# A change to a kernel

A Trainium2 kernel in Tile. Each change is traced through the code before it is run; then its result is given, and at the end why.

## The inputs

From the reference program:

~~~python
D_MODEL = 2048
BATCH = 1
SEQ = 256
DEPTH = 2
N_EVEN = (DEPTH + 1) // 2
N_ODD = DEPTH // 2
SB_HEADS = 8
SB_HEAD_DIM = 128
SB_WIDTH = SB_HEADS * SB_HEAD_DIM
SB_BLOCK = 128
GLA_HEADS = 8
GLA_DK = 64
GLA_DV = 128
GLA_K_WIDTH = GLA_HEADS * GLA_DK
GLA_V_WIDTH = GLA_HEADS * GLA_DV
GLA_GATE_RANK = 16
GLA_GATE_TAU = 16.0
GLA_CHUNK = 64
IN_SPLITS = [SB_WIDTH, 2 * SB_WIDTH, 3 * SB_WIDTH,
             3 * SB_WIDTH + GLA_K_WIDTH,
             3 * SB_WIDTH + 2 * GLA_K_WIDTH,
             3 * SB_WIDTH + 2 * GLA_K_WIDTH + GLA_V_WIDTH,
             3 * SB_WIDTH + 2 * GLA_K_WIDTH + 2 * GLA_V_WIDTH]
IN_WIDTH = 3 * SB_WIDTH + 2 * GLA_K_WIDTH + 2 * GLA_V_WIDTH + GLA_GATE_RANK
MIX_WIDTH = SB_WIDTH + GLA_V_WIDTH
S5_GROUP = 16
S5_GROUPS = D_MODEL // S5_GROUP
S5_STATE = 64
S5_DT_MIN = 1e-3
S5_DT_MAX = 1e-1
D_FF = ((8 * D_MODEL + 3 * 256 - 1) // (3 * 256)) * 256
NORM_EPS = 1e-6
kernel_name = "hybrid_stickbreak_gla_s5_trunk"
~~~

The reference program's inputs, by name, type and shape:

~~~text
x: float32 [1, 256, 2048]
norm_gains: float32 [2, 4, 2048]
w_in: float32 [1, 2048, 6160]
w_gate_up: float32 [1, 16, 512]
b_gate: float32 [1, 512]
gla_norm_gain: float32 [1, 1024]
w_out: float32 [1, 2048, 2048]
s5_lambda_re: float32 [1, 128, 64]
s5_lambda_im: float32 [1, 128, 64]
s5_log_step: float32 [1, 128]
s5_b_re: float32 [1, 128, 64, 16]
s5_b_im: float32 [1, 128, 64, 16]
s5_c_re: float32 [1, 128, 16, 64]
s5_c_im: float32 [1, 128, 16, 64]
s5_d: float32 [1, 2048]
w_glu: float32 [1, 2048, 4096]
w_ffn_in: float32 [2, 2048, 11264]
w_ffn_out: float32 [2, 5632, 2048]
~~~

## The kernel

This version passes the check below. Parts that the changes do not touch are left out, as marked.

~~~python
from contextlib import ExitStack
import numpy as np
import concourse.bass as bass
import concourse.tile as tile
from concourse import mybir
F32 = mybir.dt.float32
F32R = mybir.dt.float32r
I32 = mybir.dt.int32
AF = mybir.ActivationFunctionType
ALU = mybir.AluOpType
AX = mybir.AxisListType
PSUM = bass.MemoryType.PSUM
DRAM = bass.MemoryType.DRAM
D = 2048
KT = 16
DFF = 5632
EPS = 1e-6
EXPSET = "natural_log_exp_and_others"
def constants():
    i = np.arange(128)
    s, t = i[:, None], i[None, :]
    cols = [s == t, s >= t, s < t, np.ones((128, 128)), s < t]
    cols.append(s < 64)
    cols.append(s >= 64)
    cols.append(s % 16 == np.arange(16)[None, :])
    lev = [(s // (2 * b) == t // (2 * b)) & (s % (2 * b) < b) & (t % (2 * b) >= b) for b in (64, 32, 16, 8, 4, 2, 1)]
    return {"consts": np.concatenate([np.asarray(c, np.float32) for c in cols], axis=1),
            "masks": np.concatenate([np.asarray(c, np.float32) for c in lev], axis=1)}
C_ID, C_TRI, C_SB, C_ONE, C_PAR = 0, 128, 256, 384, 640
C_M16 = C_PAR + 2
C_W = C_M16 + 16
LOG2E = 1.4426950408889634
LN2 = (0.693145751953125, 1.4286068203094172e-06)
HALFPI = (1.5703125, 4.837512969970703125e-4, 7.549789954891882e-8)
MAGIC = 12582912.0
class Eng:
    def __init__(self, real, least, fixed, per):
        self.real, self.least, self.fixed, self.per, self.ns = real, least, fixed, per, 0.0
    def __getattr__(self, name):
        f = getattr(self.real, name)
        def call(*a, **k):
            out = a[0] if a else k.get("out")
            if hasattr(out, "shape") and name != "dma_start":
                self.ns += max(self.least, self.fixed + self.per * float(np.prod(out.shape[1:])))
            return f(*a, **k)
        return call
class Core:
    def __init__(self, nc):
        self.vector = Eng(nc.vector, 120.0, 70.0, 1.05)
        self.scalar = Eng(nc.scalar, 200.0, 200.0, 0.84)
        self.tensor, self.gpsimd, self.sync = nc.tensor, nc.gpsimd, nc.sync
class Stream:
    def __init__(self, nc, pool, raw_bufs, part_bufs):
        self.nc, self.pool = nc, pool
        self.raw_bufs, self.part_bufs = raw_bufs, part_bufs
        self.plan, self.loaded, self.split, self.used = [], [], [], 0
        self.limit, self.loans, self.lent = None, [], 0
        self.extra = []
        self.raw, self.free = set(), 0
    def add(self, w, k0, n0, kts):
        for c in range(0, kts, 4):
            self.plan.append((w, k0 + c * 128, n0))
    def buffer(self, name):
        return self.pool.tile([128, 4, 512], F32, tag="wraw", name=name, bufs=self.raw_bufs)
    def load(self):
        i = len(self.loaded)
        w, k, n = self.plan[i]
        t = self.buffer(f"wraw{i}")
        for c in ((0, 4),) if i else ((0, 2), (2, 4)):
            a, b = c
            self.nc.sync.dma_start(t[:, a:b], w[k + a * 128:k + b * 128, n:n + 512].rearrange("(c p) n -> p c n", p=128))
        self.loaded.append(t)
    def part(self, tag, name, dt=F32R):
        return self.pool.tile([128, 2, 512], dt, tag=tag, name=name, bufs=self.part_bufs)
    def convert(self, to=None):
# ... lines 76 to 80 left out
        if c in self.raw:
            self.split.append((raw, None))
            return
        hi, lo = to or (self.part("whi", f"whi{u}"), self.part("wlo", f"wlo{u}"))
        self.nc.scalar.copy(hi, raw)
        self.nc.vector.tensor_sub(lo, raw, hi.bitcast(F32))
        self.split.append((hi, lo))
        if half:
            self.reload()
    def fill(self, upto):
        upto = min(upto, 2 * len(self.plan))
        while len(self.split) < upto:
            self.convert()
    def fill_extra(self):
        if self.extra and len(self.split) // 2 < len(self.loaded):
            self.convert(self.extra.pop(0))
            return 1
        return 0
    def reload(self):
        end = len(self.plan) if self.limit is None else self.limit
        while True:
            while (self.used if self.free in self.raw else len(self.split)) >= 2 * self.free + 2:
                self.free += 1
            room = self.free + self.raw_bufs
            if len(self.loaded) < min(end, room):
                self.load()
            elif self.loans and len(self.loaded) == end and end + self.lent < room:
                self.loans.pop(0)()
                self.lent += 1
            else:
                break
    def next(self, ahead):
        self.fill(self.used + ahead)
        got, self.split[self.used] = self.split[self.used], None
        self.used += 1
        return got
class Kern:
    def __init__(self, tc, io):
        self.tc, self.nc, self.io = tc, Core(tc.nc), io
        self.bg, self.urgent, self.rest = [], [], []
        self.tail = None
    budget = 500.0
    ahead = 3
    def pump(self):
        v, a = self.nc.vector, self.nc.scalar
        v0, a0 = v.ns, a.ns
        self.step()
        for _ in range(len(self.bg)):
            g = self.bg.pop(0)
            more = True
            while more:
                if v.ns - v0 > self.budget or a.ns - a0 > self.budget:
                    self.bg.insert(0, g)
                    return
# ... lines 135 to 138 left out
            if g is not None:
                self.bg.append(g)
    def step(self):
        self.urgent = [g for g in self.urgent if next(g, self) is not self]
    def products(self, ps, acts, tb, u, part):
        hi, lo = part
        mm = self.nc.tensor.matmul
        if lo is None:
            for kk in range(2):
                k = 2 * u + kk
                mm(ps, lhsT=self.whole[k][:, tb * 128:(tb + 1) * 128], rhs=hi[:, kk, :], start=(k == 0), stop=(k == len(acts) - 1))
            return
        for kk in range(2):
            k = 2 * u + kk
            xh, xl = (a[:, tb * 128:(tb + 1) * 128] for a in acts[k])
            mm(ps, lhsT=xh, rhs=hi[:, kk, :], start=(k == 0), stop=False)
            mm(ps, lhsT=xh, rhs=lo[:, kk, :], start=False, stop=False)
            mm(ps, lhsT=xl, rhs=hi[:, kk, :], start=False, stop=(k == len(acts) - 1))
    def linear(self, blocks, acts, evac, opening=None, mid=None, hooks=None, spare=None):
        nc, ws = self.nc, self.ws
        units = len(acts) // 2
        G = 4
        for bi, nb in enumerate(blocks):
            closing = mid is not None and bi == len(blocks) - 1
            pt = self.plin([128, 2, 512])
            ps = [pt[:, 0, :], self.pbig([128, 512]) if closing else pt[:, 1, :]]
            def mm(tb, uu, part):
                self.products(ps[tb], acts, tb, uu, part)
            given = 0
            if closing and spare:
                ws.extra += spare()
            u = opening(mm) if bi == 0 and opening else 0
            end = units - G if closing else units
            while u < end:
                if bi == 0 and hooks and u in hooks:
                    hooks[u]()
                ws.reload()
                p = ws.next(self.ahead)
                mm(0, u, p)
                mm(1, u, p)
                if bi == 0 and hooks and u + 0.5 in hooks:
                    hooks[u + 0.5]()
                u += 1
                if closing and ws.extra:
                    ws.fill(ws.used + 4 + given)
                    given += ws.fill_extra()
                if u < units:
                    self.pump()
            if closing:
                ws.reload()
                parts = [ws.next(G - j) for j in range(G)]
                nc.scalar.preload_act_table(AF.Sqrt)
                for j in range(G):
                    mm(0, u + j, parts[j])
                if ws.limit is None:
                    ws.fill(ws.used + max(1, given))
                evac(nb, 0, ps[0])
                for j in range(G - 1):
                    mm(1, u + j, parts[j])
                mid()
                mm(1, units - 1, parts[-1])
                self.tail = lambda: evac(nb, 1, ps[1])
            else:
                evac(nb, 0, ps[0])
                evac(nb, 1, ps[1])
                self.pump()
    def pairwise(self, blocks, acts, evac, hooks):
# ... lines 206 to 208 left out
        for c in range(0, units, 2):
            for nb, p in zip(blocks, pt):
# ... lines 211 to 220 left out
                if c + 2 == units:
                    for tb in range(2):
                        evac(nb, tb, p[:, tb, :])
                    self.pump()
    def uid(self):
        self._n = getattr(self, "_n", 0) + 1
        return self._n
    def rstds(self, sums, width=D, between=None):
        nc = self.nc
        vs = [self.pool.tile([128, 4], F32, tag="rs", name=f"rs{self.uid()}", bufs=6) for _ in sums]
        cols = [[v[:, i:i + 1] for i in range(4)] for v in vs]
        for ss, (s, q, r, t) in zip(sums, cols):
            nc.vector.tensor_reduce(s, ss, axis=AX.X, op=ALU.add)
        for s, q, r, t in cols:
            nc.scalar.activation(q, s, AF.Sqrt, scale=1.0 / width, bias=self.eps)
        for s, q, r, t in cols:
            nc.vector.tensor_scalar(t, s, 1.0 / width, EPS, op0=ALU.mult, op1=ALU.add)
        if between:
            between()
        for s, q, r, t in cols:
            nc.vector.reciprocal(r, q)
        for s, q, r, t in cols:
            nc.vector.scalar_tensor_tensor(t, r, t, r, op0=ALU.mult, op1=ALU.mult)
        for s, q, r, t in cols:
            nc.vector.tensor_scalar(t, t, -0.5, 1.5, op0=ALU.mult, op1=ALU.add)
        for s, q, r, t in cols:
            nc.vector.tensor_mul(r, r, t)
        return [r for s, q, r, t in cols]
    def split_to(self, hi, lo, src, scale=None):
        nc = self.nc
        if scale is None:
            nc.scalar.copy(hi, src)
            nc.vector.tensor_sub(lo, src, hi.bitcast(F32))
        else:
            nc.scalar.activation(hi, src, AF.Identity, scale=scale)
            nc.vector.scalar_tensor_tensor(lo, src, scale, hi.bitcast(F32), op0=ALU.mult, op1=ALU.subtract)
    def new_x(self):
        self.xh = self.pool.tile([128, 16, 256], F32R, tag="XH", name=f"xh{self.uid()}")
        self.xl = self.pool.tile([128, 16, 256], F32R, tag="XL", name=f"xl{self.uid()}")
    def gcol(self, layer, n):
        return (layer * 4 + n) * 16
    def turn(self, tb, k4, gcol):
        p = self.pbig([128, 4, 128])
        for j in range(4):
            k = 4 * k4 + j
            self.nc.tensor.transpose(p[:, j, :], self.h[tb][:, k * 128:(k + 1) * 128], self.ident)
        self.turned(p, 4 * k4, slice(tb * 128, (tb + 1) * 128), gcol)
    def turned(self, p, k0, tok, gcol):
        nc = self.nc
        g = [self.gT[:, gcol + k0 + j:gcol + k0 + j + 1] for j in range(4)]
        for j in range(4):
            nc.scalar.activation(self.xh[:, k0 + j, tok], p[:, j, :], AF.Identity, scale=g[j])
        for j in range(4):
            hi = self.xh[:, k0 + j, tok]
            nc.vector.scalar_tensor_tensor(self.xl[:, k0 + j, tok], p[:, j, :], g[j], hi.bitcast(F32), op0=ALU.mult, op1=ALU.subtract)
    def plin(self, shape):
        return self.psum.tile(shape, F32, tag="lin", name=f"lin{self.uid()}", bufs=2)
    def pbig(self, shape):
        return self.psum.tile(shape, F32, tag="big", name=f"big{self.uid()}", bufs=2)
    def post(self, layer, which, final=False, hold=()):
        nc, pool = self.nc, self.pool
        gb = pool.tile([128, D], F32, tag="T8", name=f"gb{self.uid()}", bufs=3)
        nc.gpsimd.dma_start(gb, self.io["norm_gains"][layer, which:which + 1, :].to_broadcast([128, D]))
        yg = [pool.tile([128, D], F32, tag="T8", name=f"yg{self.uid()}", bufs=3) for _ in range(2)]
        ss = [pool.tile([128, 4], F32, tag="ss", name=f"ss{self.uid()}", bufs=4) for _ in range(2)]
        self.hss = [pool.tile([128, 4], F32, tag="hss", name=f"hss{self.uid()}", bufs=4) for _ in range(2)]
        def evac(nb, tb, ps):
            c = slice(nb * 512, (nb + 1) * 512)
            junk = self.junk()
            nc.scalar.activation(junk, ps, AF.Square, accum_out=ss[tb][:, nb:nb + 1])
            nc.vector.tensor_mul(yg[tb][:, c], ps, gb[:, c])
            if nb == 3 and tb == 0:
                close(0)
        def close(tb, r=None, blocks=range(4)):
            if r is None:
                (r,) = self.rstds([ss[tb]])
            def update(nb):
                c = slice(nb * 512, (nb + 1) * 512)
                h, y = self.h[tb][:, c], self.last.get((tb, nb), yg[tb][:, c])
                if final and tb == 0 and nb == 3:
                    nc.scalar.activation(y, y, AF.Identity, scale=r)
                    nc.gpsimd.tensor_add(h, y, h)
                else:
                    nc.vector.scalar_tensor_tensor(h, y, r, h, op0=ALU.mult, op1=ALU.add)
                if final:
                    nc.sync.dma_start(self.io["out"][0, tb * 128:(tb + 1) * 128, c], self.h[tb][:, c])
            for nb in blocks:
                if tb == 0 and nb in hold:
                    self.rest.append(lambda nb=nb: update(nb))
                else:
                    update(nb)
        self.last = {}
        self.close, self.yss = close, ss
        return evac, close, yg, gb, ss
    def junk(self):
        return self.pool.tile([128, 512], F32, tag="junk", name=f"junk{self.uid()}", bufs=1)
    def squares(self, tb, blocks=range(4)):
        for nb in blocks:
            self.nc.scalar.activation(self.junk(), self.h[tb][:, nb * 512:(nb + 1) * 512], AF.Square, accum_out=self.hss[tb][:, nb:nb + 1])
    def plan(self):
        io, ws = self.io, self.ws
        w = io["w_in"][0]
        for n0 in self.IN_ORDER:
            ws.add(w, 0, n0, 16)
        for k in (1024, 1536, 0, 512):
            for nb in range(2):
                ws.add(io["w_out"][0], k, nb * 512, 4)
        for nb in range(2, 4):
            ws.add(io["w_out"][0], 1024, nb * 512, 8)
            ws.add(io["w_out"][0], 0, nb * 512, 8)
        self.plan_ffn(0)
        self.glu_chunk = len(ws.plan)
        ws.raw = set(range(self.glu_chunk, self.glu_chunk + 4))
        for k in range(0, D, 512):
            for n0 in (D, 0):
                ws.add(io["w_glu"][0], k, n0, 4)
        for j in range(1, 4):
            ws.add(io["w_glu"][0], 0, D + j * 512, 16)
            ws.add(io["w_glu"][0], 0, j * 512, 16)
        self.plan_ffn(1)
    PARTS = ((0, 4), (4, 8), (8, 11))
    def plan_ffn(self, layer):
        io, ws = self.io, self.ws
        for a, b in self.PARTS:
            for j in range(a, b):
                ws.add(io["w_ffn_in"][layer], 0, j * 512, 16)
                ws.add(io["w_ffn_in"][layer], 0, DFF + j * 512, 16)
            for nb in range(4):
                ws.add(io["w_ffn_out"][layer], a * 512, nb * 512, (b - a) * 4)
    def ffn(self, layer, final, mid, enter):
        nc, tc = self.nc, self.tc
        with ExitStack() as stack:
            fp = ah = al = None
            rs, at = [None, None], {}
            gcol = self.gcol(layer, 2)
            def opening(mm):
                nonlocal fp, ah, al
                ws = self.ws
                parts = [ws.next(2)]
                self.tail()
                self.turn(0, 1, gcol)
                mm(0, 0, parts[0])
                parts.append(ws.next(2))
                mm(0, 1, parts[1])
                self.close(1, *self.rstds([self.yss[1]], between=lambda: ws.fill(ws.used + 2)))
                for j in (2, 3):
                    parts.append(ws.next(1))
                    mm(0, j, parts[j])
                self.turn(1, 0, gcol)
                self.turn(1, 1, gcol)
                for j in range(4):
                    mm(1, j, parts[j])
                    self.turn(j % 2, 2 + j // 2, gcol)
                    ws.fill(ws.used + (j > 0))
                enter()
                fp = stack.enter_context(tc.tile_pool(name=f"ffn{layer}", bufs=1))
                ah = fp.tile([128, 16, 256], F32R, tag="ah", name=f"ah{layer}")
                al = fp.tile([128, 16, 256], F32R, tag="al", name=f"al{layer}")
                return 4
            def stats():
                rs[:] = self.rstds(self.hss)
            def turn_a(a, k):
                yield
                p = self.pbig([128, 2, 4, 128])
                for tb in range(2):
                    for i in range(4):
                        nc.tensor.transpose(p[:, tb, i, :], a[:, tb, i * 128:(i + 1) * 128], self.ident)
                yield
                hi, lo = (t[:, k:k + 4, :].rearrange("p k (b t) -> p b k t", b=2) for t in (ah, al))
                self.split_to(hi, lo, p)
            for part, (a0, a1) in enumerate(self.PARTS):
                def evac_in(nb, tb, ps, a0=a0):
                    j, w = nb
                    if w == 0:
                        if tb == 0:
                            while self.urgent:
                                self.step()
                            at[0] = fp.tile([128, 2, 512], F32, tag="a", name=f"a{self.uid()}", bufs=1)
                        nc.scalar.activation(at[0][:, tb, :], ps, AF.Silu, scale=rs[tb])
                        return
                    a = at[0][:, tb, :]
                    nc.vector.scalar_tensor_tensor(a, ps, rs[tb], a, op0=ALU.mult, op1=ALU.mult)
                    if tb == 1:
                        self.urgent.append(turn_a(at[0], 4 * (j - a0)))
                self.linear([(j, w) for j in range(a0, a1) for w in range(2)], self.acts_x(), evac_in,
                            opening=opening if part == 0 else None, hooks={4.5: lambda: self.squares(0), 5.5: lambda: self.squares(1), 6.5: stats} if part == 0 else None)
                acts = [(ah[:, k, :], al[:, k, :]) for k in range(4 * (a1 - a0))]
                if part == 2:
                    self.got["in"] = True
                    if layer == 0:
                        self.ws.limit = self.glu_chunk
                if part == 0:
                    evac, close, yg, gb, ss = self.post(layer, 3, final, (2,) if final else ())
                    self.yg = yg
                def evac_out(nb, tb, ps, part=part):
                    y = yg[tb][:, nb * 512:(nb + 1) * 512]
                    if part == 0:
                        nc.scalar.copy(y, ps)
                        return
                    nc.vector.tensor_add(y, ps, y)
                    if part == 2:
                        nc.scalar.activation(self.junk(), y, AF.Square, accum_out=ss[tb][:, nb:nb + 1])
                        while self.rest:
                            self.rest.pop(0)()
                        z = y
                        if nb == 3 and not (final and tb == 0):
                            z = self.last[tb, nb] = ps
                        gain = lambda: nc.vector.tensor_mul(z, y, gb[:, nb * 512:(nb + 1) * 512])
                        if final and nb == 3 and tb == 1:
                            self.rest.append(gain)
                        else:
                            gain()
                        if nb == 3 and tb == 0:
                            close(0)
                self.linear(range(4), acts, evac_out, mid=mid if part == 2 else None)
    def build(self):
        nc, tc, io = self.nc, self.tc, self.io
        with tc.tile_pool(name="main", bufs=1) as pool, \
                tc.tile_pool(name="psum", bufs=2, space=PSUM) as psum, \
                tc.tile_pool(name="dram", bufs=1, space=DRAM) as dram, \
                tc.manual_schedule():
            self.pool, self.psum, self.dram = pool, psum, dram
            self.start()
            self.pools = ExitStack()
            self.layer0()
            def enter():
                self.pools.close()
                self.sp = self.pools.enter_context(tc.tile_pool(name="s5a", bufs=1))
                self.got = {}
                self.budget = 700.0
                self.bg.append(self.s5_prep())
            self.ffn(0, False, lambda: self.squares(0, (0, 1)), enter)
            assert not self.bg
            self.ahead = 3
            self.layer1()
            self.ffn(1, True, lambda: None, self.pools.close)
            self.tail()
            self.close(1, *self.rstds([self.yss[1]], between=self.rest.pop()))
    def start(self):
        nc, io, pool = self.nc, self.io, self.pool
        self.eps = pool.tile([128, 1], F32, name="eps")
        nc.vector.memset(self.eps, EPS)
        self.ws = Stream(nc, pool, 3, 5)
        self.plan()
        self.sel = pool.tile([128, C_W - C_PAR], F32, name="sel")
        ident = self.ident = pool.tile([128, 128], F32, name="ident")
        g = self.junk()[:, 0:128]
        nc.sync.dma_start(ident, io["consts"][:, C_ID:C_ID + 128])
        self.h = [pool.tile([128, D], F32, name=f"h{tb}") for tb in range(2)]
        for nb in range(4):
            for tb in range(2):
                nc.sync.dma_start(self.h[tb][:, nb * 512:(nb + 1) * 512], io["x"][0, tb * 128:(tb + 1) * 128, nb * 512:(nb + 1) * 512])
            if nb == 0:
                nc.sync.dma_start(g, io["norm_gains"].rearrange("l n (k p) -> (l n k) p", p=128))
            if nb < 3:
                self.ws.load()
        nc.sync.dma_start(self.sel, io["consts"][:, C_PAR:])
        self.gT = pool.tile([128, 128], F32, name="gT")
        self.gains = g
        self.new_x()
        self.hss = [pool.tile([128, 4], F32, tag="hss", name=f"hss_{tb}", bufs=4) for tb in range(2)]
    IN_ORDER = (3072, 3584, 4096, 4608, 5120, 5632, 0, 1024, 2048, 512, 1536, 2560)
    def t4(self, shape, what, dt=F32):
        return self.mp.tile(shape, dt, tag="T4", name=f"{what}{self.uid()}", bufs=6)
    def layer0(self):
        nc, tc, pool, io = self.nc, self.tc, self.pool, self.io
        nc.scalar.preload_act_table(AF.Sqrt)
        mp = self.pools.enter_context(tc.tile_pool(name="mix0", bufs=1))
        self.mp = mp
        self.cst = mp.tile([128, C_PAR - C_TRI], F32, name="cst")
        nc.sync.dma_start(self.cst, io["consts"][:, C_TRI:C_PAR])
        self.ones = self.cst[:, C_ONE - C_TRI:C_ONE - C_TRI + 128]
        self.og = mp.tile([128, 2, 8, 256], F32R, name="og")
        self.S = mp.tile([128, 3, 8, 128], F32, tag="S", name="S")
        self.qd = [mp.tile([128, 4, 2, 128], F32, name=f"qd{i}") for i in range(2)]
        for t in self.qd:
            nc.gpsimd.memset(t, 0.0)
        self.os = None
        self.got = {}
        rs, sc = [None, None], [None, None]
        def turn4(k4):
            p = self.pbig([128, 4, 256])
            for j in range(4):
                for tb in range(2):
                    k = 4 * k4 + j
                    nc.tensor.transpose(p[:, j, tb * 128:(tb + 1) * 128], self.h[tb][:, k * 128:(k + 1) * 128], self.ident)
            if k4 == 0:
                q = self.pbig([128, 128])
                nc.tensor.transpose(q, self.gains, self.ident)
                nc.vector.tensor_copy(self.gT, q)
                self.ws.fill(1)
            self.turned(p, 4 * k4, slice(0, 256), 0)
        def stats():
            rs[:] = self.rstds(self.hss)
            for t in range(2):
                s = mp.tile([128, 2], F32, name=f"sc{t}")
                nc.vector.tensor_scalar_mul(s[:, 0:1], rs[t], 64 ** -0.5)
                nc.vector.tensor_scalar_mul(s[:, 1:2], rs[t], 128 ** -0.5)
                sc[t] = s
            nc.scalar.preload_act_table_set(EXPSET)
        def evac(n0, tb, ps):
            scale = rs[tb]
            if n0 in (3072,):
                scale = sc[tb][:, 0:1]
            elif n0 in (0, 512):
                scale = sc[tb][:, 1:2]
            if n0 in (5120, 5632):
                return self.gla_gate(n0, tb, ps, scale)
            if n0 in (4096, 4608):
                dst = self.gv[:, tb, n0 - 4096:n0 - 3584]
            else:
                if tb == 0:
                    self.got["open"] = self.t4([128, 2, 512], f"tok{n0}_")
                dst = self.got["open"][:, tb, :]
            nc.scalar.activation(dst, ps, AF.Identity, scale=scale)
            if tb == 1:
                self.got[n0] = self.got.get("open")
        self.gv = pool.tile([128, 2, 1024], F32, tag="T8", name="gv", bufs=3)
        self.sr = pool.tile([128, 2, 1024], F32, tag="T8", name="sr", bufs=3)
        self.bg += [self.gla(rs), self.gla_levels(), self.sb_group(0), self.sb_group(1)]
        self.linear(self.IN_ORDER, self.acts_x(), evac, hooks={0: lambda: turn4(0), 1: lambda: turn4(1), 3: lambda: turn4(2), 5: lambda: turn4(3),
                                                                   4.5: lambda: self.squares(0), 5.5: lambda: self.squares(1), 6.5: stats})
        evac, close, yg, gb, ss = self.post(0, 1)
        self.run_until("gla")
        while self.os is None:
            self.pump()
        acts = [(o[:, 0, k, :], o[:, 1, k, :]) for o in (self.og, self.os) for k in range(8)]
        self.pairwise(range(2), acts, evac, {8: lambda: self.run_until("sb0"), 12: lambda: self.run_until("sb1")})
        self.ahead = 4
        self.linear(range(2, 4), acts, evac, mid=lambda: self.turn(0, 0, self.gcol(0, 2)),
                    spare=lambda: [[self.t4([128, 2, 512], "hl", F32R) for _ in range(2)] for _ in range(3)])
    def acts_x(self):
        return [(self.xh[:, k, :], self.xl[:, k, :]) for k in range(16)]
    def run_until(self, key):
        while key not in self.got:
            assert self.bg
            self.pump()
    def need(self, *keys):
        while not all(k in self.got for k in keys):
            yield
    def feat(self, src, dst):
        yield
        nc = self.nc
        p = self.pbig([128, 2, 4, 128])
        for tb in range(2):
            for j in range(4):
                nc.tensor.transpose(p[:, tb, j, :], src[:, tb, j * 128:(j + 1) * 128], self.ident)
        yield
        nc.vector.tensor_copy(dst.rearrange("p k (b t) -> p b k t", b=2), p)
    def softplus_neg_abs(self, dst, src):
        nc = self.nc
        nc.scalar.activation(dst, src, AF.Abs)
        nc.scalar.activation(dst, dst, AF.Exp, scale=-1.0)
        nc.scalar.activation(dst, dst, AF.Ln, bias=1.0)
    def gla_gate(self, n0, tb, ps, rs):
        nc = self.nc
        n = n0 - 5120
        if "grow" not in self.got:
            g = self.got["grow"] = self.t4([128, 1024], "grow")
            nc.gpsimd.dma_start(g, self.io["gla_norm_gain"].to_broadcast([128, 1024]))
        x = self.sr[:, tb, n:n + 512]
        nc.scalar.activation(x, ps, AF.Silu, scale=rs)
        nc.vector.tensor_mul(x, x, self.got["grow"][:, n:n + 512])
        if tb == 1:
            nc.scalar.preload_act_table_set(EXPSET)
            self.got[n0] = True
    def gla(self, rs):
# ... lines 588 to 591 left out
        wl = wlg[:, 0:256].rearrange("p (c n) -> p c n", c=16)
        nc.sync.dma_start(wl, io["w_in"][0][:, 6144:6160].rearrange("(c p) n -> p c n", p=128))
        wgu = wlg[0:16, 512:1024]
        nc.sync.dma_start(wgu, io["w_gate_up"][0])
        bg = mp.tile([128, 4], F32, name="bg")
        nc.sync.dma_start(bg, io["b_gate"].rearrange("o (f p) -> p (o f)", p=128))
        self.msk = mp.tile([128, 896], mybir.dt.int8, name="msk")
        mf = self.t4([128, 896], "mf")
        nc.sync.dma_start(mf, io["masks"])
        yield
        nc.scalar.copy(self.msk, mf)
        wp = self.t4([128, 2, 16, 16], "wlr_split", F32R)
        self.split_to(wp[:, 0], wp[:, 1], wl)
        dg = self.t4([128, 2, 128], "dg")
        for tb in range(2):
# ... lines 607 to 616 left out
        for tb in range(2):
# ... lines 618 to 651 left out
        S = [self.S[:, i] for i in range(3)]
        def products(out, la, ra, sa, ta, put):
            p = self.pbig([128, 8, 128])
            for f in range(4):
                for par in range(2):
                    pr = slice(par * 64, par * 64 + 64)
                    nc.tensor.matmul(p[:, 4 * par + f, :], lhsT=la[pr, f, sa:sa + 128], rhs=ra[pr, f, ta:ta + 128], start=True, stop=True)
            yield
            put(out, p)
        d = mp.tile([128, 2, 8], F32, name="qk")
# ... lines 662 to 665 left out
        for tb in range(2):
# ... lines 667 to 677 left out
            def later(x):
                return x.rearrange("p h (n two b) -> p h n two b", two=2, b=b)[:, :, :, 1, :]
# ... lines 680 to 690 left out
        o = pool.tile([128, 2, 1024], F32, tag="T8", name="go", bufs=3)
        oss = mp.tile([128, 16], F32, name="oss")
        for tb in range(2):
# ... lines 694 to 698 left out
            nc.scalar.copy(o[:, tb, :].rearrange("p (h d) -> p h d", h=8), p)
            sq = self.t4([128, 8, 128], "gsq")
            nc.scalar.activation(sq, p, AF.Square)
            yield
            nc.vector.tensor_reduce(oss[:, tb * 8:tb * 8 + 8], sq, axis=AX.X, op=ALU.add)
        self.got["scores"] = True
        yield
        v = mp.tile([128, 4, 16], F32, name="ors")
# ... lines 707 to 718 left out
        for tb in range(2):
# ... lines 720 to 728 left out
            tok = slice(tb * 128, (tb + 1) * 128)
            self.split_to(self.og[:, 0, :, tok], self.og[:, 1, :, tok], p)
        self.got["gla"] = True
    def gla_levels(self):
# ... lines 733 to 749 left out
            def view(t):
                return t.rearrange("p f (n w) -> p (f n) w", w=2 * b)
# ... lines 752 to 770 left out
    def sb_group(self, g):
# ... lines 772 to 783 left out
        W = []
        for pair in range(2):
# ... lines 786 to 810 left out
            nc.vector.scalar_tensor_tensor(z, z, 1.0, mask, op0=ALU.min, op1=ALU.mult)
            W.append(z)
        yield from self.need(2048 + g * 512)
        v = self.got.pop(2048 + g * 512)
        yield from self.need("scores")
        if self.os is None:
            self.os = mp.tile([128, 2, 8, 256], F32R, tag="S", name="os")
# ... lines 818 to 822 left out
        yield
        self.split_to(self.os[:, 0, 4 * g:4 * g + 4, :], self.os[:, 1, 4 * g:4 * g + 4, :], p)
        self.got[f"sb{g}"] = True
    def s5_prep(self):
        nc, sp, io = self.nc, self.sp, self.io
        V, dma = nc.vector, nc.sync.dma_start
        mul, add, sub = ALU.mult, ALU.add, ALU.subtract
        dram = self.dram
        self.win_d = dram.tile([16, 8, 2, 64, 128], F32, name="win_d")
        self.e_d = dram.tile([2, 64, 64, 288], F32, name="e_d")
        self.t_d = dram.tile([16, 8, 128, 128], F32, name="t_d")
        bb_d = dram.tile([2, 64, 64, 64], F32, name="bb_d")
        def st(what):
            return sp.tile([128, 2048], F32, tag="st", name=f"{what}{self.uid()}", bufs=2)
        def pw(shape, what):
            return sp.tile(shape, F32, tag="pw", name=f"{what}{self.uid()}", bufs=4)
# ... lines 839 to 847 left out
        lam = sp.tile([128, 2, 9, 64], F32, tag="lam", name="lam", bufs=1)
# ... lines 849 to 888 left out
        V.tensor_scalar_add(cs, cs, 1.0)
        m, q, cq, sq = sl[16], sl[17], sl[18], sl[19]
        V.tensor_scalar(m, k, 0.25, MAGIC, op0=mul, op1=add)
        V.tensor_scalar_add(m, m, -MAGIC)
# ... lines 893 to 896 left out
        V.tensor_scalar(m, m, -1.0, 2.0, op0=mul, op1=add)
        V.tensor_mul(sq, q, m)
        c1, s1, t = sl[20], sl[21], sl[22]
        V.tensor_mul(c1, cs, cq)
        V.tensor_mul(t, sn, sq)
        yield True
        V.tensor_sub(c1, c1, t)
        V.tensor_mul(s1, sn, cq)
        V.tensor_mul(t, cs, sq)
        V.tensor_add(s1, s1, t)
        L = [[lam[:, ri, mm] for mm in range(9)] for ri in range(2)]
# ... lines 908 to 949 left out
        self.lam8 = sp.tile([128, 4, 64], F32, name="lam8")
        dp = sp.tile([128, 16], F32, name="dp")
# ... lines 952 to 958 left out
        l16 = self.lam16 = sp.tile([128, 4, 64], F32, name="lam16")
# ... lines 960 to 969 left out
        B = st("B").rearrange("g (r h p) -> g r h p", r=2, h=16)
# ... lines 971 to 992 left out
        def flush():
            while late:
                late.pop(0)()
        win_g = self.win_d.rearrange("h j e g x -> (e g) h j x")
        def put(d, p0, o):
            for e in range(2):
                dma(d[e, p0:p0 + o.shape[1]].rearrange("p g x -> g p x"), o[64 * e:64 * e + 64])
        for p0 in range(0, 64, 8):
            flush()
            o = pw([128, 8, 2, 2, 16], "bb")
            for ri in range(2):
                for e in range(2):
                    nc.scalar.activation(o[:, :, ri, e, :], B[:, ri, :, p0:p0 + 8].rearrange("g h p -> g p h"), AF.Identity, scale=self.sel[:, e:e + 1])
            late.append(lambda o=o, p0=p0: put(bb_d, p0, o.rearrange("g p r e h -> g p (r e h)")))
            yield
        flush()
        C = st("C").rearrange("g (r p h) -> g r p h", r=2, p=64)
# ... lines 1010 to 1013 left out
        for p0 in range(0, 64, 2):
# ... lines 1015 to 1027 left out
            V.scalar_tensor_tensor(o1, o1, -1.0, t1, op0=mul, op1=sub)
            late.append(lambda o=o, p0=p0: put(self.e_d, p0, o.rearrange("g p r m h -> g p (r m h)")))
            yield
        flush()
# ... lines 1032 to 1035 left out
        def fetch(k):
            for d, s in ((t[:, 0:1152], self.e_d), (t[:, 1152:1408], bb_d)):
                n = d.shape[1]
                dma(d, s.rearrange("e p g x -> (e p) (g x)")[:, n * k:n * k + n])
        def win():
            late = []
            for h0 in range(0, 16, 4):
                b = [B[:, ri, h0:h0 + 4] for ri in range(2)]
                for j in range(8):
# ... lines 1045 to 1047 left out
                    if j == 7:
                        for ri in range(2):
                            nc.scalar.copy(o[:, :, ri, :], b[ri])
                    else:
                        l = [L[ri][7 - j].unsqueeze(1).to_broadcast([128, 4, 64]) for ri in range(2)]
                        tt = pw([128, 2, 4, 64], "tt")
# ... lines 1054 to 1059 left out
                        V.tensor_add(o[:, :, 1, :], o[:, :, 1, :], tt[:, 1])
                    late.append(lambda o=o, h0=h0, j=j: dma(win_g[:, h0:h0 + 4, 7 - j], o.rearrange("g h r p -> g h (r p)")))
                    yield
            late.pop(0)()
            self.got["win"] = True
        self.bg.append(win())
        nc.gpsimd.memset(kp[:, :, 0:112], 0.0)
        fetch(0)
# ... lines 1068 to 1085 left out
        t = self.pool.tile([128, 2, 2048], F32, tag="XH", name="ring23")
# ... lines 1087 to 1089 left out
        t = self.pool.tile([128, 4, 1024], F32, tag="XL", name="t0")
# ... lines 1091 to 1095 left out
        self.e_load(2, sp.tile([128, 4, 2, 144], F32, tag="lam", name="e2", bufs=1))
        def loan(u):
            self.wt.append(self.s5_load("w", u, self.ws.buffer(f"w{u}").rearrange("p c n -> p (c n)")))
        self.ws.loans += [lambda u=u: loan(u) for u in range(4, 7)]
    def s5_load(self, what, u, t, n=2):
        dma = self.nc.sync.dma_start
        if what == "w":
            t = t.rearrange("p (e g x) -> p e g x", e=2, g=8)
            dma(t, self.win_d.rearrange("h j e g x -> (h j) e g x")[:, :, 8 * u:8 * u + 8])
        else:
            dma(t.rearrange("p k x -> p (k x)"), self.t_d.rearrange("h j g x -> (h j) (g x)")[:, 1024 * u:1024 * (u + n)])
        return t
    def e_load(self, kt, t):
        self.e_at[kt] = t
        self.nc.sync.dma_start(t.rearrange("p q r x -> p (q r x)"), self.e_d.rearrange("e p g x -> (e p) (g x)")[:, 1152 * kt:1152 * kt + 1152])
        self.Et[kt] = [t[:, q] for q in range(4)]
    def e_halves(self, kt, ts):
        self.Et[kt], self.e_at[kt] = [], ts
        for i, t in enumerate(ts):
            self.nc.sync.dma_start(t.rearrange("p q r x -> p (q r x)"), self.e_d.rearrange("e p g x -> (e p) (g x)")[:, 1152 * kt + 576 * i:1152 * kt + 576 * i + 576])
            self.Et[kt] += [t[:, 0], t[:, 1]]
    def layer1(self):
        nc, tc, pool, ws = self.nc, self.tc, self.pool, self.ws
        un, ring, wt = self.yg, self.ring, self.wt
        def normed(tb, nb, r, eng):
            o, i = (t[tb][:, nb * 512:(nb + 1) * 512] for t in (un, self.h))
            if eng is nc.scalar:
                eng.activation(o, i, AF.Identity, scale=r)
            else:
                eng.tensor_scalar_mul(o, i, r)
        self.tail()
# ... lines 1127 to 1138 left out
        for nb, eng in enumerate((nc.vector, nc.scalar, nc.vector, nc.scalar)):
# ... lines 1140 to 1142 left out
        def t8(name):
            return pool.tile([128, 2048], F32, tag="T8", name=name, bufs=3)
        Tt, Et = self.Tt, self.Et
        def load_t(kt, t):
            n = t.shape[1] // 1024
            t = t.rearrange("p (k x) -> p k x", k=n)
            self.s5_load("t", kt, t, n)
            for i in range(n):
                Tt[kt + i] = t[:, i].rearrange("p (g x) -> p g x", g=8)
        def e_slot(t):
            return t[:, 0:1152].rearrange("p (q r x) -> p q r x", q=4, r=2)
        def part(what, i):
            return ws.part(("whi", "wlo")[i % 2], f"{what}{i}_", F32).rearrange("p c n -> p (c n)")
        wt.append(self.s5_load("w", 7, t8("w7")))
        for kt in range(4, 10):
            load_t(kt, part("t", kt))
        s5 = self.pools.enter_context(tc.tile_pool(name="s5b", bufs=1))
        def u4(name, dt=F32):
            return s5.tile([128, 1024], dt, tag="U", name=name, bufs=4)
        U = {}
        X = s5.tile([128, 4224], F32, tag="X", name="X").rearrange("p (c r g) -> p c r g", c=33, r=2)
# ... lines 1164 to 1166 left out
        def scan(hf):
            g = slice(32 * hf, 32 * hf + 32)
            def step(lam, N, P, t):
                nc.vector.tensor_mul(t[1], lam[1], P[..., ::-1, :])
                yield
                nc.vector.tensor_mul(t[0], lam[0], P)
                yield
                nc.vector.tensor_add(N, N, t[1])
                yield
                nc.vector.tensor_add(N, N, t[0])
                yield
            def pairs(c):
                l = [lam8[:, a, :, g].unsqueeze(1).to_broadcast([128, 15, 2, 32]) for a in range(2)]
                t = [u4(f"pt{hf}{c}{i}") if hf or c == 3 else part(f"pt{hf}{c}", i) for i in range(2)]
                t = [x[:, 0:960].rearrange("p (c r g) -> p c r g", r=2, g=32) for x in t]
                return step(l, X[:, c:c + 29:2, :, g], X[:, c - 1:c + 28:2, :, g], t)
            yield from pairs(2)
            lam = [lam16[:, a, :, g] for a in range(2)]
            for c in range(4, 32, 2):
                t = s5.tile([128, 2, 2, 32], F32, tag=f"sc{hf}", name=f"sc{hf}_{c}", bufs=2)
                yield from step(lam, X[:, c, :, g], X[:, c - 2, :, g], [t[:, 0], t[:, 1]])
            yield from pairs(3)
        def steps(sc, n, other=None):
            for _ in range(n):
                for i in range(4):
                    next(sc, None)
                    if other is not None and i > 1:
                        next(other, None)
        def tile_of(G):
            return (self.pbig if G < 2 else self.plin)
        def stage_a(G, tb):
            if tb == 0:
                Vt[G] = tile_of(G)([128, 4, 256])
            p = Vt[G]
            for k in range(4):
                kt = 4 * G + k
                nc.tensor.transpose(p[:, k, tb * 128:(tb + 1) * 128], un[tb][:, kt * 128:(kt + 1) * 128], self.ident)
        def stage_v(G):
            p = Vt[G]
            v = Vt[G] = part("v", G).rearrange("p (k e x) -> p k e x", k=4, e=2)
            for k in range(4):
                dst = v[:, k].rearrange("p e (h j) -> p j (e h)", j=8)
                nc.vector.transpose(dst, p[:, k].rearrange("p (c j) -> p j c", j=8)[:, ::-1])
        def stage_b(G):
            p = tile_of(G)([128, 4, 2, 128])
            for k in range(4):
                for e in range(2):
                    nc.tensor.transpose(p[:, k, e, :], Vt[G][:, k, e, :], self.ident)
            U[G] = u4(f"U{G}").rearrange("p (k e x) -> p k e x", k=4, e=2)
            nc.scalar.copy(U[G], p)
        def stage_x(G):
            p = tile_of(G)([128, 4, 2, 2, 64])
            Xt[G] = part("xt", G).rearrange("p (k r x) -> p k r x", k=4, r=2)
            for k in range(4):
                kt = 4 * G + k
                for e in range(2):
                    for q in range(4):
                        nc.tensor.matmul(p[32 * q:32 * q + 32, k, e], lhsT=U[G][:, k, e, 32 * q:32 * q + 32], rhs=wt[kt // 2][:, e, 4 * (kt % 2) + q, :], start=True, stop=True)
            copy = nc.vector.tensor_copy if G < 2 else nc.scalar.copy
            for k in range(4):
                copy(Xt[G][:, k].rearrange("p r (e s) -> p e r s", e=2), p[:, k])
        def stage_t(G):
            p = tile_of(G)([128, 2, 4, 128])
            for ri in range(2):
                for k in range(4):
                    nc.tensor.transpose(p[:, ri, k, :], Xt[G][:, k, ri, :], self.ident)
            for c0, c1, copy in ((0, 16, nc.scalar.copy), (16, 32, nc.vector.tensor_copy if G < 2 else nc.scalar.copy)):
                for ri in range(2):
                    dst = X[:, 1 + c0:1 + c1, ri, 16 * G:16 * G + 16].rearrange("p c (k q) -> p k q c", q=4)
                    copy(dst, p[:, ri].rearrange("p k (q c) -> p k q c", q=4)[:, :, :, c0:c1])
        def within(G):
            y = Y[G] = (self.plin if G < 2 else self.pbig)([128, 2, 4, 128])
            for k in range(4):
                kt = 4 * G + k
                for e in range(2):
                    for q in range(4):
                        nc.tensor.matmul(y[32 * q:32 * q + 32, e, k], lhsT=U[G][:, k, e, 32 * q:32 * q + 32],
                                         rhs=Tt[kt][:, 2 * q + e, :], start=(k == 0), stop=False, skip_group_check=True)
# ... lines 1245 to 1286 left out
        def out(G):
            for kt in range(4 * G, 4 * G + 4):
                et = Et.pop(kt)
                for ri in range(2):
                    for e in range(2):
                        pr = slice(64 * e, 64 * e + 64)
                        for q in range(4):
                            nc.tensor.matmul(Y[G][32 * q:32 * q + 32, e, kt % 4], lhsT=X[pr, 0:32, ri, 4 * kt + q], rhs=et[q][pr, ri, 16:144],
                                             start=False, stop=(kt % 4 == 3 and ri == 1), skip_group_check=True)
                if kt in (0, 1):
                    self.e_halves(kt + 8, self.e_at[kt])
# ... lines 1298 to 1307 left out
        def high(*Gs):
            for G in Gs:
                for k in (0, 2):
                    nc.scalar.copy(self.xh[:, 4 * G + k:4 * G + k + 2], g[G][:, k:k + 2])
        def low(*Gs):
            for G in Gs:
                for k in (0, 2):
                    s = slice(4 * G + k, 4 * G + k + 2)
                    nc.vector.tensor_sub(self.xl[:, s], g[G][:, k:k + 2], self.xh[:, s].bitcast(F32))
# ... lines 1317 to 1323 left out
        def later(G):
            def f():
                out(G)
                high(G)
                low(G)
            return f
        def first(G):
            def f():
                high(G)
                low(G)
            return f
        self.glu(s5, {6: later(2), 7: later(3), 9: first(0), 11: first(1)})
    def glu(self, s5, hooks):
        nc, ws = self.nc, self.ws
        got = {}
        def evac(nb, tb, ps):
            j, w = nb
            if w == 0:
                if tb == 0:
                    got["s"] = s5.tile([128, 2, 512], F32, tag="U", name=f"gsg{self.uid()}", bufs=4)
                nc.scalar.activation(got["s"][:, tb, :], ps, AF.Sigmoid)
                return
            if "p" not in got:
# ... lines 1347 to 1349 left out
            y = yg[tb][:, c]
            nc.vector.tensor_mul(y, ps, got["s"][:, tb, :])
            nc.scalar.activation(self.junk(), y, AF.Square, accum_out=ss[tb][:, j:j + 1])
            nc.vector.tensor_mul(y, y, gb[:, c])
            if j == 3 and tb == 0:
                close(0)
        def spare():
            t = [self.sp.tile([128, 4, 512], F32R, tag="st", name=f"hl{i}", bufs=2) for i in range(2)]
            t = [x[:, i:i + 2, :] for x in t for i in (0, 2)]
            x = s5.tile([128, 4224], F32R, tag="X", name="hlx")
            t += [x[:, i:i + 1024].rearrange("p (c n) -> p c n", c=2) for i in range(0, 4096, 1024)]
            return list(zip(t[::2], t[1::2]))
# ... lines 1362 to 1365 left out
INPUTS = ("x", "norm_gains", "w_in", "w_gate_up", "b_gate", "gla_norm_gain", "w_out", "s5_lambda_re", "s5_lambda_im",
          "s5_log_step", "s5_b_re", "s5_b_im", "s5_c_re", "s5_c_im", "s5_d", "w_glu", "w_ffn_in", "w_ffn_out")
def host_layout(inputs):
    arrays = {n: np.ascontiguousarray(inputs[n]) for n in INPUTS}
    for n in INPUTS:
        if n.startswith("s5_") and n != "s5_d":
            a = arrays[n][0]
            if a.ndim == 3:
                a = a.swapaxes(1, 2)
            arrays[n] = np.ascontiguousarray(a.reshape((64, 2) + a.shape[1:]).swapaxes(0, 1).reshape((1,) + a.shape))
    arrays.update(constants())
    return arrays
def kernel(**inputs):
    import concourse.bacc as bacc
    from concourse.bass_utils import run_bass_kernel_spmd
    nc = bacc.Bacc("TRN2", target_bir_lowering=False, num_devices=1)
    arrays = host_layout(inputs)
    io = {n: nc.dram_tensor(n, a.shape, mybir.dt.from_np(a.dtype), kind="ExternalInput").ap() for n, a in arrays.items()}
    io["out"] = nc.dram_tensor("out", (1, 256, D), F32, kind="ExternalOutput").ap()
    with tile.TileContext(nc) as tc:
        Kern(tc, io).build()
    return run_bass_kernel_spmd(nc, [arrays], core_ids=[0]).results[0]["out"]
~~~

## The check

Each version is built for the chip and then run in the instruction-level simulator with its race detector on. The run must end, and the outputs must be finite and agree with the reference within bounds. A version can fail by a data race, a semaphore race, a deadlock, NaN or inf, wrong values, a read of memory that it has not written, or a refusal by the build. The simulator fills memory that was never written with NaN and refuses most reads of bytes that still belong to an earlier tile. Tile gives a tile its slot at its first write; tiles of one tag take their slots in the order in which the code first writes them, while other ready work may be reordered; a deadlock over slots is found when the kernel is built.

## Change 1, to the kernel above

~~~diff
--- before.py
+++ after.py
@@ -388,6 +388,23 @@
                 yield
                 hi, lo = (t[:, k:k + 4, :].rearrange("p k (b t) -> p b k t", b=2) for t in (ah, al))
                 self.split_to(hi, lo, p)
+            def move_a(a, k):
+                yield
+                t = fp.tile([128, 4, 4, 2, 32], F32, tag="sq", name=f"sq{self.uid()}", bufs=2)
+                for tb in range(2):
+                    nc.vector.transpose(t[:, :, :, tb, :], a[:, tb, :].rearrange("p (k q c) -> p k q c", q=4, c=32))
+                yield
+                m = fp.tile([128, 4, 4, 2, 32], F32, tag="mv", name=f"mv{self.uid()}", bufs=2)
+                for i in range(4):
+                    for q in range(4):
+                        nc.sync.dma_start(m[32 * q:32 * q + 32, :, i], t[32 * i:32 * i + 32, :, q])
+                    yield
+                yield
+                yield
+                for tb in range(2):
+                    hi, lo = (t[:, k:k + 4, tb * 128:tb * 128 + 128].rearrange("p k (i c) -> p k i c", c=32) for t in (ah, al))
+                    self.split_to(hi, lo, m[:, :, :, tb, :])
+                    yield
             for part, (a0, a1) in enumerate(self.PARTS):
                 def evac_in(nb, tb, ps, a0=a0):
                     j, w = nb
@@ -401,7 +418,7 @@
                     a = at[0][:, tb, :]
                     nc.vector.scalar_tensor_tensor(a, ps, rs[tb], a, op0=ALU.mult, op1=ALU.mult)
                     if tb == 1:
-                        self.urgent.append(turn_a(at[0], 4 * (j - a0)))
+                        self.urgent.append((move_a if final else turn_a)(at[0], 4 * (j - a0)))
                 self.linear([(j, w) for j in range(a0, a1) for w in range(2)], self.acts_x(), evac_in,
                             opening=opening if part == 0 else None, hooks={4.5: lambda: self.squares(0), 5.5: lambda: self.squares(1), 6.5: stats} if part == 0 else None)
                 acts = [(ah[:, k, :], al[:, k, :]) for k in range(4 * (a1 - a0))]
~~~

### Trace

1. The diff, hunk by hunk.
 - Hunk 1 adds the generator `move_a(a, k)` inside `ffn`. New tags in pool `fp`: "sq" and "mv", each [128, 4, 4, 2, 32] F32 with bufs=2. It uses VectorE transposes from `a` into `t`, 16 DMAs on the sync queue from `t` into `m`, then `split_to` from `m` into `ah` and `al` at columns k..k+3. It has many `yield` lines and touches no PSUM.
 - Hunk 2 changes the append in `evac_in` so that layer 1 (`final` true) queues `move_a` instead of `turn_a`. Layer 0 keeps `turn_a`.

2. Is the layout right? The VectorE transpose works in 32×32 blocks, as the Trainium skill states on the vector engine. Input `a[:, tb, :]` is viewed as [128, 4 k, 4 q, 32 c]. For partition block i, t[32i+c, k, q, tb, r] = a[32i+r, tb, 128k+32q+c]. The DMA `m[32 * q:32 * q + 32, :, i]` from `t[32 * i:32 * i + 32, :, q]` moves [32, 4, 2, 32] to the same shape, so m[32q+c, k, i, tb, r] holds feature 128k+32q+c of token 32i+r of block tb. The split writes `ah[:, k:k+4, tb*128:tb*128+128]` viewed as [128, 4, 4 i, 32], from `m[:, :, :, tb, :]`, also [128, 4, 4, 32]. Token 32i+r lands at tb*128+32i+r, which is what `turn_a` delivers. The layout closes at that line.

3. Are the operands legal? `a`, `t` and `m` are F32 in SBUF, and the DMA touches only SBUF. Partition moves go through dim 0 on both sides, with starts 32q and 32i. The tail of each DMA run is 2×32 contiguous floats. The `split_to` without scale does a ScalarE copy to F32R and a VectorE subtract with both inputs starting at partition 0. Nothing here is refused by a rule that the Trainium skill gives.

4. Space: each new tile is 4·4·2·32·4 = 4096 bytes per partition, four of them 16 KiB. `fp` holds ah 16, al 16, a 4, plus 16 = 52 KiB. The main pool holds wraw 24, whi and wlo 40, T8 24, XH and XL 32, h 16, junk 2, and under 3 KiB of small tiles: about 141 KiB. The sum is near 193 KiB, well under the roughly 208 KiB usable. `enter` for layer 1 is `self.pools.close`, so the s5 pools are gone by then.

5. How many resumptions does `move_a` need? `step` calls `next` once on every urgent generator, and `pump` calls `step` once.
 - next 1: stops at the first `yield`.
 - next 2: both transposes.
 - next 3, 4, 5, 6: allocate `m`, then DMAs for i = 0, 1, 2, 3.
 - next 7 and next 8: the two bare yields.
 - next 9: split for tb = 0.
 - next 10: split for tb = 1.
 - next 11: exhausted.
 For comparison, `turn_a` does its transposes at next 2 and its split at next 3.

6. Is that enough for a middle block? Take part 0, j = 1. The append occurs in `evac_in` for (1, 1), tb = 1, and the `self.pump()` after the two evacs gives next 1. Block (2, 0) has 16 units, so 15 pumps follow inside it under `if u < units`. These give next 2 to next 11 and more. Before a new `a` is allocated, `while self.urgent: self.step()` drains the rest. Columns 4..7 are written long before any output matmul, and `a` with bufs=1 is no longer being read by later code.

7. What about the last block of the part, j = 3, k = 12? The append occurs in `evac_in` for (3, 1), tb = 1, and the ending pump gives next 1. No later `evac_in` with w == 0 comes before the down projection, so that drain is not met. The following call is `self.linear(range(4), acts, evac_out, ...)` with acts of 16 entries, units = 8, and `mid` None, so `closing` is false and `end` = 8.
 - u = 0: matmuls read columns 0, 1. Pump: next 2.
 - u = 1: columns 2, 3. Pump: next 3.
 - u = 2: next 4. u = 3: next 5. u = 4: next 6. u = 5: columns 10, 11; next 7.
 - u = 6: `mm(0, u, p)` and `mm(1, u, p)` read columns 12 and 13. The generator has only passed the first bare yield. Pump: next 8.
 - u = 7: columns 14 and 15 are read. u becomes 8, so no pump.
 - `evac(nb, 0, ...)`, `evac(nb, 1, ...)`, then `self.pump()`: next 9, the first split.
 The writes to `ah[:, 12:16]` and `al[:, 12:16]` are thus traced after the matmuls of the first output block that read them.

8. Does anything else drain `urgent` between? `evac_out` for part 0 only does `nc.scalar.copy(y, ps)` and returns. The assignment of `acts`, `self.post(...)` and `linear` up to u = 6 contain no `step` beyond the pumps. The unseen lines of `pump` sit inside its loop over `self.bg`; the `self.step()` that advances `urgent` is printed above that loop. No printed line adds background work in layer 1, and `assert not self.bg` precedes it.

9. Could the tracked dependencies still put the split ahead of the matmul? Tile derives edges from accesses in traced order. A read traced before the write gets a write-after-read edge, so the split waits for the matmul, not the reverse. No semaphore can supply data that the earlier matmul needs.

10. What do the bytes hold at u = 6 in part 0? `ah` and `al` are fresh tiles of pool `ffn1`, created in `opening`. Their only writers are the splits in `move_a`; columns 0..11 came from j = 0, 1, 2, and columns 12..15 have no writer yet. The pool was opened after `self.pools.close()`, so its space may carry bytes of released tiles, or never-written fill. Either way the TensorE operand is unwritten under this tile. It is certain on every schedule, since the order comes from program order.

11. Remaining places. For part 1 the same count makes block 0 read part 0's leftover columns 12..15, a stale-value fault that comes later. For part 2, units = 6 and k = 8, and u = 4 reads columns 8, 9 after next 5 only, stale again. The sq/mv rotation is harmless: generators are drained before the next `a`, and their slots get ordinary waits.

12. Weighing: layout, legality and space hold, and no cycle of waits appears. The first fault met is in layer 1, part 0, first output block, unit 6, where the matmul reads `ah[:, 12]` and `al[:, 12]` before anything has written them. NaN in the output would only be the consequence of that read, and the stale values in parts 1 and 2 come after it. The forecast is a failure by a read of unwritten or foreign bytes.

Verdict before the run: it reads memory that it has not written, or goes out of bounds (chance of passing: 3 in 100).

### Result

The version read memory that it had not written, or went out of bounds.

~~~text
RuntimeError: Attempt to read data for sbuf tensor ah1_11390 (id: 1531) accessed memory that's potentially conflicting with
  - hl0_11058 (line 1374, 
~~~

## Trying a fix

Steps 7 and 10 found this fault: `ah1_11390` is their `ah` of layer 1, and `hl0_11058`, line 1374, is the earlier tile behind the unwritten bytes; the message is cut there. The last generator must finish before its columns' first matmul, whose unit is 6, 6 and 4 by part.

~~~diff
--- before.py
+++ after.py
@@ -450,5 +450,8 @@
                         if nb == 3 and tb == 0:
                             close(0)
-                self.linear(range(4), acts, evac_out, mid=mid if part == 2 else None)
+                def drain():
+                    while self.urgent:
+                        self.step()
+                self.linear(range(4), acts, evac_out, mid=mid if part == 2 else None, hooks={2 * (a1 - a0) - 2: drain})
     def build(self):
         nc, tc, io = self.nc, self.tc, self.io
~~~

In block 0 the hook runs before `mm(0, u, p)` at units 6, 6 and 4. It advances `move_a` from next 7, or from next 5 in part 2, through both splits. Layer 0 finds `urgent` empty. No tile is added, and the drained work waits only on `a` and its own DMAs, so no slot cycle is expected. What remains is a wrong value or race in the DMA layout, hidden until now; the trace's layout argument makes that unlikely. Chance of passing: 88 in 100.

The patched version passed the check.

The run confirms that the reads are gone and that the layout holds in the simulator; the patched version was not run on a chip. It cures the fault and keeps `move_a` for each `j`. It gives up the spacing of the last `j`'s remaining resumptions. Against the forecast, "waits only on `a` and its own DMAs" omits, in parts 1 and 2, the previous part's matmuls on `ah` and `al`.

## Why change 1 failed

The code's rule: a generator must issue its writes before the consuming loop issues its reads. Before the change `turn_a` protected these lines, as its split is resumption 3, issued after unit 1, ahead of units 6, 6 and 4.

A chip would be harmed too, by the code: those matmuls take old bytes into the first output block's sums (not run).

The trace in hindsight. The forecast was right. Step 7 decided it, and its count holds. Step 6 is false in its count: `units = len(acts) // 2` gives block (2, 0) 8 units and 7 inner pumps, not 16 and 15, so the pumps reach only resumption 8 and the drain in `evac_in` does the splits. Its conclusion for the middle blocks still holds.

Step 10 left open whether the bytes were never written or foreign; the message settles it as a conflict with an earlier tile. Step 11's later faults also recount, for part 1 at unit 6 and for part 2 at unit 4. Neither was reached in the failing run, and the patched version has neither, since its hook follows the length of each part.

Step 8 mentions left-out lines of `pump`, but rests on the printed `self.step()` above the loop.

To carry over. When a generator advanced once per pump gains yields, count its resumptions up to the write against the pumps before the first read, for the last item of each part as well, where no later drain of the urgent list comes first.
